# A change to a kernel

A Trainium2 kernel in raw Bass. Each change is traced through the code before it is run; then its result is given, and at the end why.

## The inputs

From the reference program:

~~~python
D_MODEL = 1024
BATCH = 1
SEQ = 512
DEPTH = 1
MIX_WIDTH = D_MODEL
MLSTM_WIDTH = D_MODEL // 2
MLSTM_HEADS = 4
MLSTM_HEAD_DIM = MLSTM_WIDTH // MLSTM_HEADS
CHUNK = 64
CONV_WIDTH = 4
POOL_WIDTH = MIX_WIDTH - MLSTM_WIDTH
POOL_WINDOWS = (2, 4, 8, 16)
POOL_GROUP = POOL_WIDTH // len(POOL_WINDOWS)
N_IN = 4 * MLSTM_WIDTH + 2 * MLSTM_HEADS + POOL_WIDTH
MEM_LEN = 256
XATTN_HEADS = 4
XATTN_HEAD_DIM = D_MODEL // XATTN_HEADS
N_EXPERTS = 16
N_GROUPS = 4
EXPERTS_PER_GROUP = N_EXPERTS // N_GROUPS
TOP_K = 2
D_EXPERT = D_MODEL // 4
MOE_BLOCK = 128
DEEPNORM_ALPHA = (2 * DEPTH) ** 0.25
DEEPNORM_BETA = (8 * DEPTH) ** -0.25
LN_EPS = 1e-5
GRID_W = 64
CTX_LEN = 256
N_MIXERS = 3
HY_ORDER = 2
HY_FILTER_WIDTH = 64
HY_EMB_DIM = 33
HY_INNER_MLPS = 2
HY_DECAY_TARGET = 1e-2
HY_SHORT_DECAY_PCT = 0.3
HY_LONG_DECAY_PCT = 1.5
RW_HEAD_DIM = 64
RW_HEADS = D_MODEL // RW_HEAD_DIM
RW_DECAY_LORA = max(32, int(round(1.8 * D_MODEL ** 0.5 / 32)) * 32)
RW_GN_EPS = 64e-5
def setup_inputs(seed=0):
    out = dict(first_inputs(seed))
    for name, value in second_inputs(seed + 1).items():
        if name != "x":
            out[name + "_2"] = value
    return out
def setup_inputs(seed=0):
    import zlib
    import numpy as np
    out = dict(_drawn_inputs(seed))
    spreads = {}
    factors = {'b_i': 64.0,
     'head_norm_g': 4.231,
     'router_bias': 2.877,
     'ln_moe_b': 2.857,
     'hy_b_in_2': 3.639,
     'hy_conv_b_2': 3.456,
     'hy_f_b1_2': 2.795,
     'hy_f_freq_2': 8.0,
     'hy_b_out_2': 3.732,
     'pool_scale': 3.311}
    for name, (base, spread) in spreads.items():
        noise = np.random.default_rng([zlib.crc32(name.encode()), seed]).standard_normal(out[name].shape)
        drawn = base * np.exp(spread * noise) if base else spread * noise
        out[name] = __import__('jax').numpy.asarray(drawn.astype(out[name].dtype))
    for name, factor in factors.items():
        out[name] = (out[name] * factor).astype(out[name].dtype)
    return out
~~~

## The kernel

This version passes the check below. Parts that the changes do not touch are left out, as marked.

~~~python
from contextlib import ExitStack
import numpy as np
import concourse.bass as bass
from concourse import mybir
P = 128
D = 1024
KD = D // P
S = 512
ST = S // P
MEM = 256
HEADS = 4
DH = 128
XDH = 256
NE = 16
NGRP = 4
FE = 256
FF = 2048
EPG = NE // NGRP
PAIRS = 16
PLACES = PAIRS * 128 - 64
CAP = 64
POOLW = (2, 4, 8, 16)
KEYS = (0, 2, 1, 3)
MIXERS = (4, 5, 6, 7, 0, 1, 2, 3)
HW = 64
EMB = 33
UNIT = 2048
COLS = UNIT // KD
RING = 5
RING1 = 9
RING2 = 16
WHOLE = 12
ALPHA = 2.0 ** 0.25
LN_EPS = 1e-5
MOD_EPS = 1e-6
NEG = -1.0e30
F32 = mybir.dt.float32
F32R = mybir.dt.float32r
ALU = mybir.AluOpType
ACT = mybir.ActivationFunctionType
AX = mybir.AxisListType.X
STREAM = [("mod", 24), ("in", 10), ("mix", 4), ("xkv", 8), ("xq", 4), ("xo", 4), ("hyin", 12), ("hyout", 4)]
BASE = {}
_n = 0
for _name, _units in STREAM:
    BASE[_name] = _n
# ... lines 47 to 53 stand in the diff
IN_ORDER = (0, 1, 2, 3, 4, 5, 8, 9, 6, 7)
MOD_EARLY = 16
MOD_SUMS = 4
SPECTRUM_AT = [(2 * f + 1, 2 * f + 2) for f in range(6)] + [(13, 13), (14, 15)]
def starting_at(p):
    return [f for f, at in enumerate(SPECTRUM_AT) if at[0] == p]
def ending_at(p):
    return [f for f, at in enumerate(SPECTRUM_AT) if at[1] == p]
def split_slot(n):
    return n % RING if n < HYIN_END else HYOUT_SLOT[n - HYIN_END]
def uses_through(u):
    return u + 1 + (MOE1_UNITS if u >= TURN["hyin"] else 0)
def experts_of(p):
    return 1 if p == PAIRS - 1 else 2
# ... lines 68 to 75 stand in the diff
VAT = {}
_n = 0
for _name, _units in VECS:
    VAT[_name] = _n
    _n += _units
NVEC = _n
TWO_PI = 6.283185307179586
PI_HI = 6.28125
PI_LO = TWO_PI - PI_HI
ROUND = 12582912.0
PI_IN = 3.1415925
QUARTERS = 4
QC = D // QUARTERS
CHUNKS = 2 * QUARTERS
HALF = S // 2
def folded_tables():
    n = 2 * S
    t, g = np.arange(HALF), np.arange(HALF)
    even = 2.0 * np.pi * (((2 * t[:, None] + 1) * (2 * g[None, :])) % (2 * n)) / (2 * n)
    odd = 2.0 * np.pi * (((2 * t[:, None] + 1) * (2 * g[None, :] + 1)) % (2 * n)) / (2 * n)
    sine = np.sin(even)
    sine[:, 0] = 1.0 - 2.0 * (t % 2)
    mats = np.stack([np.cos(even), np.cos(odd), sine, np.sin(odd)])
# ... lines 99 to 142 left out
        self.sem, self.n, self.i, self.per, self.first = sem, 0, None, 0, 0
    def at(self, more=0):
# ... lines 145 to 160 left out
def build(nc, ins, out):
    with ExitStack() as ctx:
        def sb(name, shape):
            return ctx.enter_context(nc.sbuf_tensor(name, shape, F32))
        def sem(name):
            return ctx.enter_context(nc.semaphore(name))
        def under(name, shape):
            with nc.sbuf_tensor(name, shape, F32) as tensor:
                return tensor
        def part(name, shape):
            return ctx.enter_context(nc.sbuf_tensor(name, shape, F32R))
        ring = under("ring", [P, WHOLE, UNIT])
# ... lines 173 to 180 left out
        ident = sb("ident", [P, P])
# ... lines 182 to 194 left out
        spill_expert = ctx.enter_context(nc.sbuf_tensor("spill_expert", [1, NE], mybir.dt.int32))
        row_of = ctx.enter_context(nc.sbuf_tensor("row_of", [P, PAIRS], mybir.dt.int32))
# ... lines 197 to 218 left out
        def region(r, at=0, tiles=KD, width=S):
            return arena[:, r, at:at + tiles * width].rearrange("p (k n) -> p k n", k=tiles)
        def low_region(r, at=0, tiles=KD, width=S):
            return arena_low[r][:, at:at + tiles * width].rearrange("p (k n) -> p k n", k=tiles)
        mod_in = [arena[:, 5, UNIT * b:UNIT * b + UNIT].rearrange("p (k n) -> p k n", k=KD) for b in range(2)]
        mod_in.append(ring[:, RING, :].rearrange("p (k n) -> p k n", k=KD))
# ... lines 225 to 247 left out
        k_out = ring[:, RING1, :].rearrange("p (a j n) -> p a j n", a=2, j=4)
        fw3 = ring[:, RING1 + 1, :]
        window = [ring[:, RING1 + 2, 1024 * b:1024 * b + 1024].rearrange("p (k n) -> p k n", k=ST) for b in range(2)]
# ... lines 251 to 266 left out
            return psum.rearrange("p b n -> p (b n)")[:, at:at + 176 * ST].rearrange("p (t n) -> p t n", t=ST)
        u_pad = arena[:, 4, 0:528]
        pool_a = arena[:, 4, 528:1056]
        pool_b = arena[:, 4, 1056:1584]
        rows = [arena[0:HEADS, 4, 1584 + 512 * n:2096 + 512 * n] for n in range(4)]
        mixed = region(5)
        decays = [region(2, 2048 * b, ST) for b in range(2)]
        centred = [region(4, 512 * b, ST, P) for b in range(2)]
        squares = region(4, 1024, ST, P)
        mem_t, k_x = region(3, 0, KD, MEM), region(3, 2048, KD, MEM)
        v_x = region(4, 0, 2, D)
        p_exps = [region(4, 2048, 4, MEM), region(2, 0, 4, MEM)]
        p_t = region(4, 3072, 2)
        def soft(h, t, n):
            return tiny[:, t, 3 * (h % 2) + n:3 * (h % 2) + n + 1]
        q_x, o_x = region(5), region(1)
        mem_high, mem_low = low_region(4, 2048, KD, MEM), low_region(3, 0, KD, MEM)
        x1_low, o_x_low = low_region(2), low_region(1)
        x_tok = region(1, 0, ST, D)
        low_hot, high_hot = region(5, 0, 2 * ST, P), region(5, 1024, 2 * ST, PAIRS)
        picked = [region(3, 0, ST, D), region(4, 0, ST, D)]
        x_blk = [arena[:, 4, D * r:D * r + D] for r in range(2)]
        x_blk_t = [region(4, 2 * D + D * r, KD, P) for r in range(2)]
# ... lines 290 to 295 stand in the diff
        y_places = nc.dram_tensor("y_places", (PLACES, D), F32, kind="Internal").ap()
        moe1_w = ins["moe1"].rearrange("g (m u) p n -> (g m) u p n", u=3)
        pos = region(5)
        h2 = region(4)
        u_hy = [region(1), region(2), region(3)]
        h2_low, z_low = low_region(4), low_region(1)
        fold_table = [arena_low[5][:, UNIT * a:UNIT * a + UNIT].rearrange("p (m k n) -> p m k n", m=4, k=2)
                      for a in range(2)]
        back_table = ring[:, 4, :].rearrange("p (m k n) -> p m k n", m=4, k=2)
        folded = [ring[:, 9, 1024 * b:1024 * b + 1024].rearrange("p (m a n) -> p m a n", m=2, a=2) for b in range(2)]
        zf_high = [arena_low[4][:, 1024 * b:1024 * b + 1024].rearrange("p (a k n) -> p a k n", a=2, k=2)
                   for b in range(2)]
        zf_low = [arena_low[4][:, 2048 + 1024 * b:3072 + 1024 * b].rearrange("p (a k n) -> p a k n", a=2, k=2)
                  for b in range(2)]
        by_kc = [ring[:, 2 * b, :].rearrange("p (j a n) -> p j a n", j=4, a=2) for b in range(2)]
        by_ks = [ring[:, 2 * b + 1, :].rearrange("p (j a n) -> p j a n", j=4, a=2) for b in range(2)]
        k_in = [ring[:, 6 + b, :].rearrange("p (a j n) -> p a j n", a=2, j=4) for b in range(2)]
        forward_np, inverse_np = folded_tables()
        fold_const = [nc.inline_tensor(a, f"fold_table{n}").ap() for n, a in enumerate(parts_of(forward_np))]
        back_const = nc.inline_tensor(inverse_np, "back_table").ap()
        taps_np, signs_np = filter_tables()
        tap_const = [nc.inline_tensor(a, f"tap_table{n}").ap() for n, a in enumerate(parts_of(taps_np))]
        signs_const = nc.inline_tensor(signs_np, "signs").ap()
# ... lines 319 to 328 left out
        moe2_slot = [ring[:, 3, :], ring[:, 4, :]] + [arena[:, 3, UNIT * b:UNIT * b + UNIT] for b in range(2)]
        for u in range(4):
            moe2_slot += [ring[:, HYOUT_SLOT[u], :], ring[:, RING + 1 + (HYIN_END + u) % HIGH, :]]
        moe2_slot += [ring[:, 10, :], ring[:, 11, :]] + [arena[:, 1, UNIT * b:UNIT * b + UNIT] for b in range(2)]
# ... lines 333 to 349 left out
        s_arrived = [sem(f"arrived{r}") for r in range(RING)]
        s_arrived2 = [sem(f"expert_arrived{r}") for r in range(RING2)]
        s_used = sem("units_used")
# ... lines 353 to 395 left out
        s_rstd = sem("rstd")
        s_hn = sem("head_scaled")
        s_turn = sem("head_turned")
        s_ho = sem("head_out")
        s_mix, s_mixe = sem("mix_filled"), sem("mix_emptied")
        s_res = sem("residual_sum")
        s_lnc = sem("ln_centred")
        s_lnq = sem("ln_square")
        s_lnm = sem("ln_scaled")
        s_lno = sem("ln_out")
        s_mem = sem("mem_in")
        s_xe = sem("scores_exp")
        s_xp = sem("probs_ready")
        s_pread = sem("probs_read")
        s_em = sem("den_floor")
        s_ohg = sem("gated_onehots")
        s_aff = sem("affinities")
        s_r0 = sem("logits_shifted")
        s_r1 = sem("logits_exp")
        s_pick = sem("experts_picked")
        s_place = sem("places_known")
        s_spill = sem("spill_experts")
        s_hot = sem("places_parted")
# ... lines 419 to 425 stand in the diff
        s_back = [sem(f"rows_back{t}") for t in range(ST)]
        s_cmb = sem("experts_summed")
        s_spec = sem("last_spectrum_done")
        s_rowv, s_rown = sem("row_inverse_var"), sem("rows_normal")
        s_plast = sem("last_pos_added")
        s_rowe = sem("rows_emptied_by_dve")
        s_pos = sem("pos_in")
        s_px = sem("pos_added")
        s_uc = sem("hy_conv")
        s_tab = sem("fold_tables_in")
        s_kin = [sem(f"spectrum_in{b}") for b in range(2)]
        s_fold = sem("z_folded")
        s_tf, s_te = sem("fold_turned"), sem("fold_emptied")
        s_if, s_ie = sem("inverse_filled"), sem("inverse_emptied")
        s_by = sem("spectrum_products")
        s_fix = sem("spectrum_ends")
        s_k = sem("spectrum_summed")
        s_zb = sem("z_biased")
        s_zu = sem("z_updates")
        s_z1 = sem("z_next")
        s_hyo = [sem(f"hyout_arrived{u}") for u in range(4)]
        s_top = sem("top_ready")
# ... lines 448 to 451 left out
        block = ctx.enter_context(nc.Block())
        @block.sync
        def _(sp):
            used = Count(s_used)
            turn = [0]
            arrived = s_arrived
            def load(src, dst_shape=None):
                slots = len(arrived)
                slot_ = turn[0] % slots
                if used.i is not None or turn[0] >= slots:
                    sp.wait_ge(s_used, used.at(1 - slots))
                dst = moe2_slot[slot_] if arrived is s_arrived2 else ring[:, slot_, :]
                if dst_shape is not None:
                    dst = dst_shape(dst)
                sp.dma_start(dst, src).then_inc(arrived[slot_], 16)
                used.n += 1
                turn[0] += 1
# ... lines 469 to 478 left out
            sp.dma_start(ring[:, 0, 0:half], ins["stream"][BASE["in"]][:, 0:half]).then_inc(s_first, 16)
            sp.dma_start(x[:, 2:4, :], ins["x"][:, 2:4, :]).then_inc(s_x[1], 16)
            sp.dma_start(ring[:, 0, half:UNIT], ins["stream"][BASE["in"]][:, half:UNIT]).then_inc(arrived[0], 16)
            used.n += 1
            turn[0] += 1
# ... lines 484 to 488 left out
            load(ins["stream"][BASE["in"] + 1])
            for dst, src in small:
                sp.dma_start(dst, src).then_inc(s_vec, 16)
            load(ins["stream"][BASE["in"] + 2])
            modulation_in(0)
            load(ins["stream"][BASE["in"] + 3])
            modulation_in(1)
            modulation_in(2)
            load(ins["stream"][BASE["in"] + 4])
            for half in range(2):
                at = slice(HW * half, HW * half + HW)
                sp.dma_start(fvec[at, :], ins["fvecs"]).then_inc(s_net, 16)
                sp.dma_start(fw1[:, at], ins["fw1"]).then_inc(s_net, 16)
                sp.dma_start(fw2[:, :, at], ins["fw2"]).then_inc(s_net, 16)
            sp.dma_start(zfeat, zfeat_const).then_inc(s_net, 16)
            for u in range(RING, 14):
                for n in range(2 * (u - RING) + 3, 2 * (u - RING) + 5):
                    if n <= MOD_EARLY:
                        modulation_in(n)
                load(ins["stream"][BASE["in"] + (IN_ORDER[u] if u < len(IN_ORDER) else u)])
            for u in range(MOD_EARLY + 1, MOD_EARLY + 3):
                modulation_in(u)
            sp.wait_ge(s_ho, HEADS)
            sp.dma_start(mem_t, ins["mem"]).then_inc(s_mem, 16)
            for u in range(16):
                load(ins["stream"][BASE["xkv"] + u])
                if u == 0:
                    for n in range(MOD_EARLY + 3, MOD_EARLY + 6):
                        modulation_in(n)
                if u in (2, 3):
# ... lines 519 to 529 stand in the diff
                sp.wait_ge(s_lno, 2 * KD)
                for a in range(2):
                    sp.dma_start(arena_low[2][:, UNIT * a:UNIT * a + UNIT].bitcast(F32), tap_const[a])\
                        .then_inc(s_tapin, 16)
                for half in range(2):
                    at = slice(HW * half, HW * half + HW)
                    sp.dma_start(fw3[at, :], ins["fw3"][:, UNIT * half:UNIT * half + UNIT]).then_inc(s_tapin, 16)
                sp.dma_start(arena_low[5][:, 3584:3584 + QC].bitcast(F32), signs_const).then_inc(s_tapin, 16)
                window_in(0)
                window_in(1)
            for p in range(PAIRS + 1):
                if p == NE // 2:
                    sp.wait_ge(s_spill, 1)
                if p in (5, 9):
                    q = 2 if p == 5 else 3
# ... lines 545 to 559 stand in the diff
            sp.dma_start(pos, ins["pos"]).then_inc(s_pos, 16)
            sp.wait_ge(s_back[ST - 1], 32)
            for u in range(12):
                load(ins["stream"][BASE["hyin"] + u])
                if u == RING + 1:
                    sp.wait_ge(s_px, ST - 1)
                    sp.wait_ge(s_plast, 1)
                    for a in range(2):
                        sp.dma_start(arena_low[5][:, UNIT * a:UNIT * a + UNIT].bitcast(F32), fold_const[a]).then_inc(s_tab, 16)
            def spectrum_in(i):
                order, q = i // QUARTERS, i % QUARTERS
                sp.dma_start(ring[:, 6 + i % 2, :].rearrange("p (r n) -> p r n", r=8),
                             ins["spectra"][2 * (q // 2) + order, :, :, QC * (q % 2):QC * (q % 2) + QC])\
                    .then_inc(s_kin[i % 2], 16)
            def hyout_in(u):
                sp.dma_start(ring[:, HYOUT_SLOT[u], :], ins["stream"][BASE["hyout"] + u]).then_inc(s_hyo[u], 16)
                used.n += 1
            sp.wait_ge(s_used, uses_through(HYIN_END - 2))
            sp.wait_ge(s_kst, 16 * CHUNKS)
            spectrum_in(0)
            sp.dma_start(ring[:, 4, :], back_const).then_inc(s_tab, 16)
            sp.wait_ge(s_used, uses_through(HYIN_END - 1))
            spectrum_in(1)
# ... lines 583 to 592 left out
            arrived, turn[0] = s_arrived2, 0
            with sp.Fori(0, NE // 2) as i:
                used.enter(i, 48)
                for name in ("w1", "w3"):
                    for k in range(KD):
                        for e in range(2):
                            if name == "w1" and e == 0 and 2 <= k < 6:
                                sp.wait_ge(s_used, uses_through(HYIN_END + k - 2))
                            load(ins[name][2 * i + e, k])
                for k in range(KD):
                    for e in range(2):
                        load(ins["w2"][2 * i + e, k].rearrange("(a p) n -> p a n", a=2),
                             lambda d: d.rearrange("p (a n) -> p a n", a=2))
                used.leave(NE // 2)
# ... lines 607 to 610 left out
        @block.gpsimd
        def _(pool):
            pool.memset(ones[:], 1.0).then_inc(s_const, 1)
            pool.memset(mean_w[:], 1.0 / D).then_inc(s_const, 1)
            pool.memset(ident[:], 0.0).then_inc(s_const, 1)
# ... lines 616 to 621 left out
            pool.affine_select(out=ident[:], in_=ident[:], compare_op=ALU.not_equal, fill=1.0, base=0,
# ... lines 623 to 652 left out
                modulation(u)
            pool.affine_select(out=tri[:], in_=ones[:], compare_op=ALU.is_ge, fill=0.0, base=0,
                               pattern=[[1, P]], channel_multiplier=-1).then_inc(s_const, 1)
            pool.iota(first64[:], pattern=[[CAP, NE]], base=0, channel_multiplier=0,
                      allow_small_or_imprecise_dtypes=True).then_inc(s_const, 1)
            pool.iota(steps64[:], pattern=[[CAP, 8]], base=CAP, channel_multiplier=0,
                      allow_small_or_imprecise_dtypes=True).then_inc(s_const, 1)
            pool.iota(token_no[:], pattern=[[P, ST]], base=0, channel_multiplier=1,
                      allow_small_or_imprecise_dtypes=True).then_inc(s_const, 1)
            def block_in(p):
                held = CAP * experts_of(p)
                pool.indirect_dma_start(x_blk[p % 2][0:held, :], None, x_rows,
                                        bass.IndirectOffsetOnAxis(ap=row_of[0:held, p:p + 1], axis=0))\
                    .then_inc(s_xblk[p % 2], 16)
            def fold_sum(f):
                pool.wait_ge(s_eo, 2 * f + 2)
                pool.tensor_tensor(tap_fold[:, 0], even_odd[:, :, 0:2, :], even_odd[:, :, 2:4, :], ALU.add)\
                    .then_inc(s_folds, 1)
            pool.wait_ge(s_rows, 1)
            pool.wait_ge(s_xrow, 16 * ST)
            block_in(0)
            block_in(1)
# ... lines 675 to 681 stand in the diff
                        fold_sum(f + 1)
            pool.wait_ge(s_spec, 1)
            pool.wait_ge(s_place, 1)
            for r in range(2):
                pool.wait_ge(s_yst[r], 16 * (PAIRS // 2 + r))
            for t in range(ST):
                for k in range(2):
                    pool.indirect_dma_start(picked[k][:, t, :], None, y_places,
                                            bass.IndirectOffsetOnAxis(ap=place_of[:, k, t:t + 1], axis=0))\
                        .then_inc(s_back[t], 16)
            pool.wait_ge(s_pos, 16)
            for t in range(ST - 1):
                at = slice(P * t, P * t + P)
                if t < 2:
                    pool.wait_ge(s_ea, ROWS_BACK + 2 * t + 2)
                else:
                    pool.wait_ge(s_rowe, 2)
                pool.tensor_tensor(x[:, :, at], x[:, :, at], pos[:, :, at], ALU.add).then_inc(s_px, 1)
            for i in range(CHUNKS):
                kc, ks = by_kc[i % 2], by_ks[i % 2]
                pool.wait_ge(s_by, i + 1)
                pool.tensor_copy(kc[0:1, 0, 1, :], ks[0:1, 0, 1, :]).then_inc(s_fix, 1)
# ... lines 704 to 713 left out
        @block.tensor
        def _(pe):
            bk_a = Banks(psum, [0, 1, 2, 3], s_ma, s_ea)
            bk_d = Banks(psum, [4, 5, 6, 7], s_md, s_ed)
            unit_no = Count(s_used)
            turn = [0]
            owed = []
            arrived = s_arrived
            def begin(b):
                if b.filled.i is not None or b.filled.n >= len(b.banks):
                    pe.wait_ge(b.emptied.sem, b.filled.at(1 - len(b.banks)))
                return b.bank()
            def mm(o, lhs, rhs, start, stop, ends=None, tr=False):
                if tr:
                    ins_ = pe.transpose(o, lhs, rhs)
                else:
                    ins_ = pe.matmul(o, lhs, rhs, start=start, stop=stop)
                if ends is not None:
                    ends.filled.inc(ins_)
                elif owed:
                    ins_.then_inc(owed.pop(0), 1)
                return ins_
# ... lines 736 to 741 left out
            def unit():
                slots = len(arrived)
                slot_ = turn[0] % slots
                turns = turn[0] // slots + 1
                v = 16 * turns if unit_no.i is None else unit_no.i * (16 * unit_no.per // slots) + 16 * turns
                pe.wait_ge(arrived[slot_], v)
                turn[0] += 1
                unit_no.n += 1
                return moe2_slot[slot_] if arrived is s_arrived2 else ring[:, slot_, :]
            def used():
                owed.append(s_used)
            def enter(i, rounds, per_units, per_a, per_d):
# ... lines 754 to 756 left out
                return turn[0], rounds
            def leave(entry):
# ... lines 759 to 761 left out
                turn[0] = t0 + unit_no.per * rounds
            low_parts = Count(s_wlo)
            tiles_split = [0]
            def split_unit(wait=True):
# ... lines 766 to 769 left out
                turn[0] += 1
# ... lines 771 to 776 left out
            def project(units, high, low, b, n=S, fresh=0, halves=False, busy=0, then=lambda u: None):
                for u in range(units):
                    if u == 0 and fresh:
                        w = split_unit(not halves)
                        o = [begin(b), begin_next(b)]
                        keep_busy(o[0], busy)
# ... lines 783 to 794 left out
                        used()
# ... lines 796 to 804 left out
                    used()
                    then(u)
            def project_tok(units, high, low, tiles, b, then=lambda u: None):
                for u in range(units):
# ... lines 809 to 815 left out
                    used()
                    then(u)
            def to_tokens(src):
                for t in range(ST):
                    for half in range(2):
                        o = begin(bk_a)
                        for n in range(4):
                            mm(o[:, P * n:P * n + P], src[:, 4 * half + n, P * t:P * t + P], ident[:], True, True,
                               bk_a if n == 3 else None, tr=True)
            def keep_busy(o, n):
                for _ in range(n):
                    mm(o[:, 0:P], ones[:], mean_w[:], True, True)
# ... lines 828 to 830 left out
            def token_means(src, ready, first=0, each=0):
                o = begin(bk_d)
                keep_busy(o, first)
                spare = begin_next(bk_d) if each else None
                for k in range(KD):
                    if k:
                        keep_busy(spare, each)
# ... lines 838 to 841 left out
            def along_rows(stat, ready=lambda: None, first=0):
                o = begin(bk_d)
                keep_busy(o, first)
                ready()
                for t in range(ST):
                    pick = ident[:, 32 * t:32 * t + 1].broadcast_to([P, P])
# ... lines 848 to 855 left out
            def modulation(first, b=bk_a):
                o = begin(b)
                if first < MOD_EARLY:
                    keep_busy(o[:, P:2 * P], 2)
# ... lines 860 to 866 left out
                mm(o[:, 4:5], ident[:], ones[:, 0:1], True, True).then_inc(s_msum, 1)
                mm(o[:, 4:5], ident[:], ones[:, 0:1], True, True, b)
# ... lines 869 to 899 left out
            for n in range(2):
                for t in range(ST):
                    at = HEADS * (ST * n + t)
                    mm(o[:, at:at + HEADS], rows[3 * n][:, P * t:P * t + P], ident[0:HEADS, 0:HEADS],
                       True, True, bk_a if n == 1 and t == ST - 1 else None, tr=True)
# ... lines 905 to 915 left out
            keep_busy(begin(bk_a), 4)
# ... lines 917 to 921 left out
            def largest(h):
                if h:
                    pe.wait_ge(s_exp, ST * h)
                pick = ident[0:HEADS, h:h + 1].broadcast_to([HEADS, P])
# ... lines 926 to 942 left out
            def turned(h):
# ... lines 944 to 946 left out
                for t in range(ST):
                    ins_ = mm(psum[:, 7, P * t:P * t + P], centred[h % 2][:, t, :], ident[:], True, True, tr=True)
# ... lines 949 to 963 left out
            mix_w = [split_unit() for _ in range(2)]
            mix_o = [bk_m.bank(n) for n in range(4)]
            for last in range(2):
                for n in range(4):
# ... lines 968 to 978 left out
                    if last and n % 2 == 1:
                        used()
# ... lines 981 to 1012 left out
            for h in range(HEADS):
# ... lines 1014 to 1017 left out
                for m in range(2):
                    o = begin(bk_a)
                    for t in range(ST):
                        mm(o[:, P * t:P * t + P], p_exp[:, t, P * m:P * m + P], ident[:], True, True,
                           bk_a if t == ST - 1 else None, tr=True)
                owed.append(s_pread)
# ... lines 1024 to 1032 left out
            def router_logits(m, src, ready, b):
                o = begin(b)
                keep_busy(o, 4)
                mm(o[:, 0:NE * ST], ident[:], aff.rearrange("p t e -> p (t e)")[:, 0:NE * ST], True, False)
# ... lines 1037 to 1040 left out
                        mm(o[:, NE * t:NE * t + NE], src[:, k, P * t:P * t + P], router[:, m, k, :], False, last,
                           b if last else None)
            router_logits(0, x, lambda k: pe.wait_ge(s_lno, KD + k + 1), bk_a)
            note["router"] = bk_a.filled.n
            to_tokens(x)
            o = begin(bk_d)
            keep_busy(o, 7)
            pe.wait_ge(s_const, 15)
            pe.wait_ge(s_pick, 1)
            chosen = route[:, 5, :].rearrange("p (t e) -> p t e", e=NE)
            for t in range(ST):
                for t2 in range(t):
                    mm(o[:, NE * t:NE * t + NE], ones[:], chosen[:, t2, :], t2 == 0, False)
                mm(o[:, NE * t:NE * t + NE], tri[:], chosen[:, t, :], t == 0, True)
            for t in range(ST):
                mm(o[:, NE * ST:NE * ST + NE], ones[:], chosen[:, t, :], t == 0, t == ST - 1,
                   bk_d if t == ST - 1 else None)
            o = begin(bk_d)
            keep_busy(o, 24)
            pe.wait_ge(s_hot, 1)
            for n in range(2 * ST):
                mm(o[:, 0:PAIRS], low_hot[:, n, :], high_hot[:, n, :], n == 0, n == 2 * ST - 1,
# ... lines 1063 to 1069 stand in the diff
                    keep_busy(begin(bk_d), 5)
                pe.wait_ge(s_xblk[p % 2], 16 * (p // 2 + 1))
# ... lines 1072 to 1099 stand in the diff
                o = begin(bk_a)
                pe.wait_ge(s_hid, p + 1)
                for j in range(2):
                    mm(o[:, P * j:P * j + held], hid[at, p % 2, P * j:P * j + P], ident[at, at], True, True,
# ... lines 1104 to 1110 stand in the diff
                    for j in range(2):
                        for n in range(2):
                            mm(o[CAP * n:CAP * n + CAP, :], hid_t[p % 2][:, j, 0:CAP],
                               w[0][:, D * j + 512 * n:D * j + 512 * n + 512], j == 0, j == 1,
                               bk_a if j == 1 and n == 1 else None)
                    used()
                    return
                for n in range(2):
                    o = begin(bk_a)
                    for j in range(2):
                        for e in range(experts_of(p)):
                            mm(o[CAP * e:CAP * e + CAP, :], hid_t[p % 2][:, j, CAP * e:CAP * e + CAP],
                               w[e][:, D * j + 512 * n:D * j + 512 * n + 512], j == 0, j == 1,
                               bk_a if j == 1 and e == experts_of(p) - 1 else None)
                for _ in range(experts_of(p)):
                    used()
            def taps(f):
                q, order = f // 2, f % 2
                if f == 0:
                    pe.wait_ge(s_sin, 3)
                    pe.wait_ge(s_tapin, 16 * 5)
                for half in range(2):
                    begin(bk_d)
                    pe.wait_ge(s_ed, bk_d.filled.at(2 - len(bk_d.banks)))
                    o = [bk_d.bank(d) for d in range(2)]
                    for n in range(2):
                        t = 2 * half + n
                        for d in range(2):
                            rows_ = slice(HW * d, HW * d + HW)
                            mm(o[d][:, QC * n:QC * n + QC], net[rows_, P * t:P * t + P],
                               fw3[rows_, D * order + QC * q:D * order + QC * q + QC], True, True,
# ... lines 1142 to 1181 left out
            for p in range(1, PAIRS - 1):
# ... lines 1183 to 1186 left out
                for f, (first, second) in enumerate(SPECTRUM_AT):
                    for odd, at in enumerate((first, second)):
                        if at == p and p < PAIRS - 2:
# ... lines 1190 to 1197 left out
            up(PAIRS - 1)
            spectrum(CHUNKS - 1, 0)
            hidden_turned(PAIRS - 1)
            down(PAIRS - 2)
            down(PAIRS - 1)
            spectrum(CHUNKS - 1, 1)
            owed.append(s_spec)
            sums(CHUNKS - 1)
            for _ in range(PADS):
                o = begin(bk_a)
                mm(o[:, 0:1], ident[:], ones[:, 0:1], True, True)
                mm(o[:, 0:1], ident[:], ones[:, 0:1], True, True, bk_a)
            assert not owed
            arrived, turn[0] = s_arrived, phase_a
            assert bk_a.filled.n == ROWS_BACK, bk_a.filled.n
            def rows_turned(t):
                keep_busy(begin_next(bk_d), 36 if t == 0 else 7)
                pe.wait_ge(s_rown, t + 1)
                for half in range(2):
                    o = begin(bk_a)
                    for j in range(4):
                        n = 4 * half + j
                        mm(o[:, P * j:P * j + P], x_tok[:, t, P * n:P * n + P], ident[:], True, True,
                           bk_a if j == 3 else None, tr=True)
# ... lines 1222 to 1242 left out
            def fold_turned(i):
                pe.wait_ge(s_fold, i + 1)
                for a in range(2):
                    o = begin(bk_t)
                    for k in range(2):
                        for m in range(2):
                            mm(o[:, QC * k + P * m:QC * k + P * m + P], folded[i % 2][:, m, a, P * k:P * k + P],
                               ident[:], True, True, bk_t if k == 1 and m == 1 else None, tr=True)
# ... lines 1251 to 1293 left out
            keep_busy(begin(bk_a), 4)
# ... lines 1295 to 1308 left out
            keep_busy(o, 3)
            read(bk_d)
            for n in range(2):
                mm(o[:, P * n:P * n + P], token_sums[n], ident[:], True, True, bk_d if n else None, tr=True)
            assert bk_a.filled.n == ROOT_ROWS, bk_a.filled.n
            o = begin(bk_a)
            keep_busy(o, 8)
            pe.wait_ge(s_rstd, HEADS + ln_no[0])
            for t in range(ST):
                pick = ident[:, 32 * t:32 * t + 1].broadcast_to([P, P])
                mm(o[:, P * t:P * t + P], pick, ln_stat[:, 1, :], True, True, bk_a if t == ST - 1 else None)
            o = begin(bk_d)
            keep_busy(o, 13)
            pe.wait_ge(s_aff, 1)
            for t in range(ST):
                mm(o[0:NE, P * t:P * t + P], aff[:, t, 0:NE], ident[:], True, True,
                   bk_d if t == ST - 1 else None, tr=True)
            spare = begin(bk_d)
            for half in range(2):
                for t in range(ST):
                    o = begin(bk_a)
                    for n in range(4):
                        k = 4 * half + n
                        if t == 0:
                            keep_busy(spare, 2)
                            pe.wait_ge(s_lno, 3 * KD + k + 1)
                        mm(o[:, P * n:P * n + P], x[:, k, P * t:P * t + P], ident[:], True, True,
                           bk_a if n == 3 else None, tr=True)
            note["h_rows"] = bk_a.filled.n
            o = begin(bk_d)
            keep_busy(o, 2)
            pe.wait_ge(s_top, 1)
            for t in range(ST):
                mm(o[:, NE * t:NE * t + NE], mask_t[:, P * t:P * t + P], ident[0:NE, 0:NE], True, True,
                   bk_d if t == ST - 1 else None, tr=True)
# ... lines 1344 to 1351 left out
            keep_busy(begin(bk_d), 9)
            pe.wait_ge(s_ea, note["h_rows"])
            assert not owed
            arrived, turn[0] = s_arrived2, 0
            note["moe2_a"], note["moe2_d"] = bk_a.filled.n, bk_d.filled.n
            with pe.Fori(0, NE // 2) as i:
# ... lines 1358 to 1361 left out
                for b in (bk_a, bk_d):
# ... lines 1363 to 1365 left out
                    for k in range(KD):
# ... lines 1367 to 1370 left out
                        w = [unit(), unit()]
# ... lines 1372 to 1376 left out
                        used()
                        used()
                for n in range(4):
                    o = begin(bk_d)
                    for j in range(4):
                        f = 4 * n + j
                        mm(o[:, P * j:P * j + P], hid2[:, 0, P * f:P * f + P], ident[:], True, True,
                           bk_d if j == 3 else None, tr=True)
                pe.wait_ge(s_ohg, i + 1)
                for n in range(2):
                    o = begin(bk_a)
                    for j in range(2):
                        mm(o[:, P * j:P * j + P], onehot_g[:, 2 * n + j, :], ident[:], True, True,
                           bk_a if j == 1 else None, tr=True)
# ... lines 1391 to 1394 left out
                for k in range(KD):
                    w = [unit(), unit()]
# ... lines 1397 to 1402 left out
                    used()
                    used()
# ... lines 1405 to 1430 left out
        @block.scalar
        def _(act):
# ... lines 1433 to 1446 left out
            def split(units=1):
                for _ in range(units):
# ... lines 1449 to 1453 left out
                    if n >= HIGH:
                        act.wait_ge(s_used, uses_through(n - HIGH))
                    high_parts.inc(act.activation(w_high[n % HIGH][:], ring[:, split_slot(n), :], ACT.Copy))
# ... lines 1457 to 1478 left out
            def whole(steps):
                for _ in steps:
# ... lines 1481 to 1497 left out
            act.activation(w_high[0][:, 0:half], ring[:, 0, 0:half], ACT.Copy).then_inc(s_fwhi, 1)
# ... lines 1499 to 1502 left out
            high_parts.inc(act.activation(w_high[0][:, half:UNIT], ring[:, 0, half:UNIT], ACT.Copy))
# ... lines 1504 to 1659 left out
            def silu_of(p):
                held = CAP * experts_of(p)
                at = slice(P - held, P) if p == PAIRS - 1 else slice(0, held)
                act.wait_ge(s_md, note["up", p])
                o = psum[:, 4 + (note["up", p] - 1) % 4, :]
                act.activation(silu1[at, p % 2, :], o[0:held, 0:FE], ACT.Silu).then_inc(s_si1, 1)
            def hidden_out(p):
                held = CAP * experts_of(p)
                empty(take()[:, 0:2 * P].rearrange("p (k n) -> p k n", k=2)[:, :, 0:held], hid_t[p % 2][:, :, 0:held])
# ... lines 1669 to 1693 left out
            for p in range(1, PAIRS - 1):
# ... lines 1695 to 1702 left out
                for f, (first, second) in enumerate(SPECTRUM_AT):
                    for odd, at in enumerate((first, second)):
                        if at == p and p < PAIRS - 2:
                            spectrum_out(f, odd)
            silu_of(PAIRS - 1)
            spectrum_out(CHUNKS - 1, 0)
            hidden_out(PAIRS - 1)
            block_out(PAIRS - 2)
            last_block_out(PAIRS - 1)
# ... lines 1712 to 1829 left out
        @block.vector
        def _(dve):
# ... lines 1832 to 1867 left out
            def split(units=1):
                for _ in range(units):
# ... lines 1870 to 1872 left out
                    low_parts.inc(tt(w_low[slot_][:], ring[:, slot_, :], w_high[n % HIGH][:].bitcast(F32),
# ... lines 1874 to 1910 left out
            tt(w_low[0][:, 0:half], ring[:, 0, 0:half], w_high[0][:, 0:half].bitcast(F32), ALU.subtract)\
# ... lines 1912 to 1915 left out
            low_parts.inc(tt(w_low[0][:, half:UNIT], ring[:, 0, half:UNIT], w_high[0][:, half:UNIT].bitcast(F32),
# ... lines 1917 to 2241 left out
            do(tt(high_hot, iota[:, 0:PAIRS].rearrange("p (o j) -> p o j", o=1).broadcast_to([P, 2 * ST, PAIRS]),
                  upper.rearrange("p (n o) -> p n o", o=1).broadcast_to([P, 2 * ST, PAIRS]), ALU.is_equal))
# ... lines 2244 to 2254 left out
            ts(spill_expert[:], spilled[0:1, :], float(NE - 1), ALU.min).then_inc(s_spill, 1)
            done(ts(row_of[:], take()[:, 0:PAIRS], float(S - 1), ALU.min))
# ... lines 2257 to 2266 left out
            def block_turned(p):
                held = CAP * experts_of(p)
                for half in range(2):
                    o = take().rearrange("p (k n) -> p k n", k=4)
                    done(dve.tensor_copy(x_blk_t[p % 2][:, 4 * half:4 * half + 4, 0:held], o[:, :, 0:held]))
# ... lines 2272 to 2347 left out
            for p in range(PAIRS):
                held = CAP * experts_of(p)
                o = take()
                dve.wait_ge(s_si1, p + 1)
                if p < PAIRS - 1:
                    up_part, at = o[:, FE:2 * FE], slice(0, P)
                else:
                    up_part, at = o[CAP:P, 0:FE], slice(CAP, P)
# ... lines 2356 to 2360 left out
                if 0 < p < PAIRS - 1:
# ... lines 2362 to 2440 left out
            for n in range(3 * KD):
# ... lines 2442 to 2452 left out
                if n == 3 * KD - 3:
                    dve.wait_ge(s_uc, KD)
                    dve.wait_ge(s_used, uses_through(HYIN_END - 3))
# ... lines 2456 to 2594 left out
            for _ in range(CAP // 8):
# ... lines 2596 to 2704 left out
def _layout(a):
# ... lines 2706 to 2715 left out
    up = up.reshape(NE, 2, 4, P, 2 * FE).transpose(0, 1, 3, 2, 4).reshape(NE, 2, P, UNIT)
    down = a["w_down"][0].reshape(NE, 2, P, D).transpose(0, 2, 1, 3).reshape(NE, 1, P, UNIT)
    moe1 = np.concatenate([up, down], 1).reshape(NGRP, 3 * EPG, P, UNIT)
    parts = {
        "mod": slabs(a["mod_w_2"][0]), "in": slabs(np.concatenate([w_in[:, :m], w_in[:, m + 8:]], 1)),
        "mix": slabs(a["w_mix_out"][0]), "xkv": slabs(a["w_xkv"][0]), "xq": slabs(a["w_xq"][0]),
        "xo": slabs(a["w_xo"][0]), "hyin": slabs(a["hy_w_in_2"][0]),
# ... lines 2723 to 2733 left out
    return {
        "moe1": moe1,
        "stream": np.concatenate([parts[name] for name, _ in STREAM]),
        "vecs": np.concatenate([cols(vecs[name]) for name, _ in VECS], 1),
# ... lines 2738 to 2748 left out
def kernel(**inputs):
# ... lines 2750 to 2756 left out
    ins = {name[3:]: nc.dram_tensor(name, v.shape, F32, kind="ExternalInput").ap() for name, v in arrays.items()}
    ins["spectra"] = nc.dram_tensor("in_spectra", (4, P, 8, 512), F32, kind="Internal").ap()
# ... lines 2759 to 2763 left out
~~~

## The check

Each version is built for the chip and then run in the instruction-level simulator with its race detector on. The run must end, and the outputs must be finite and agree with the reference within bounds. A version can fail by a data race, a semaphore race, a deadlock, NaN or inf, wrong values, a read of memory that it has not written, or a refusal by the build. The simulator fills memory that was never written with NaN and refuses most reads of bytes that still belong to an earlier tile. The race detector takes semaphore waits and drains, with what follows from them, as order. Queue order serves between TensorE's matmuls and transposes, except in the row-tile case below; on another engine it does not order a compute instruction's write after an earlier compute instruction's read, whatever the distance. It also counts as data races, when nothing orders them, two engines on one PSUM bank and 32-partition quadrant, reads included; two matmuls from different row tiles of one tiling mode into one bank and quadrant; and two Pool instructions in which different Q7 cores both read or both write the same 16 partitions, the cores being counted from each operand's start partition. A wait on an engine's compute instruction covers its earlier compute instructions. Most reads of SBUF or PSUM bytes last written under another tensor's name are refused, padding included.

## Change 1, to the kernel above

~~~diff
--- before.py
+++ after.py
@@ -47,7 +47,19 @@
     _n += _units
 UNITS = _n
 HIGH = 4
-MOE1_UNITS = 6 * PAIRS - 3
+BLOCKS = 2 * PAIRS - 1
+MOE1_UNITS = 2 * BLOCKS
+UP_SLOTS, DOWN_SLOTS = 3, 3
+def moe1_uses():
+    up_at, down_at, n = [], [], 0
+    for p in range(PAIRS + 1):
+        for at, q in ((up_at, p), (down_at, p - 1)):
+            for block in range(2 * q, min(2 * q + 2, BLOCKS)):
+                if block >= 0:
+                    n += 1
+                    at.append(n)
+    return up_at, down_at
+UP_USED, DOWN_USED = moe1_uses()
 HYOUT_SLOT = [5, 0, 1, 2]
 TURN = {name: BASE[name] - BASE["in"] for name, _ in STREAM[1:]}
 HYIN_END = TURN["hyin"] + 12
@@ -68,8 +80,6 @@
 ROWS_BACK = 156
 PADS = 3
 ROOT_ROWS = ROWS_BACK + 2 * ST + 3 * KD + KD
-def first_up(p):
-    return 0 if p == 0 else 6 * p - 2
 VECS = [("conv", 32), ("head_g", 4), ("pool_scale", 4), ("ln_mix_g", 8), ("ln_mix_b", 8), ("ln_x_g", 8),
         ("ln_x_b", 8), ("ln_moe_g", 8), ("ln_moe_b", 8), ("mod_b", 48), ("ln_g2", 16), ("ln_b2", 16),
         ("hy_b_in", 24), ("hy_conv_w", 72), ("hy_conv_b", 24), ("hy_f_bias", 16), ("hy_b_out", 8), ("c", 8)]
@@ -290,6 +300,11 @@
         silu1, hid = region(5, 0, 2, FE), region(5, 2 * FE, 2, FE)
         hid_t = [region(5, 4 * FE + 2 * P * r, 2, P) for r in range(2)]
         y_blk = [arena[:, 5, 6 * FE + D * r:6 * FE + D * r + D] for r in range(2)]
+        def up_slot(block):
+            r = 2 * (block % UP_SLOTS)
+            return ring[:, r:r + 2, :].rearrange("p a n -> p (a n)")
+        def down_slot(block):
+            return ring[:, 2 * UP_SLOTS + block % DOWN_SLOTS, :]
         def row_stat(t, n, width=1):
             return route[:, 1 + t, n:n + width]
         x_rows = nc.dram_tensor("x_rows", (S, D), F32, kind="Internal").ap()
@@ -419,7 +434,8 @@
         s_rows = sem("rows_of_places")
         s_xrow = sem("token_rows_stored")
         s_xblk = [sem(f"block_in{r}") for r in range(2)]
-        s_arrived1 = [sem(f"moe1_arrived{r}") for r in range(RING1)]
+        s_upin = [sem(f"moe1_up_in{r}") for r in range(UP_SLOTS)]
+        s_downin = [sem(f"moe1_down_in{r}") for r in range(DOWN_SLOTS)]
         s_si1 = sem("silu1")
         s_hid = sem("hidden1")
         s_yst = [sem(f"block_out{r}") for r in range(2)]
@@ -519,11 +535,21 @@
                     modulation_in(MOD_EARLY + 4 + u)
             sp.wait_ge(s_used, used.at())
             phase_a = turn[0]
-            arrived, turn[0] = s_arrived1, 0
-            def expert(p, e):
-                if 2 * p + e < NE:
-                    return 2 * p + e
-                return sp.value_load(spill_expert[0:1, 2 * p + e - NE:2 * p + e - NE + 1], min_val=0, max_val=NE - 1)
+            def expert(block):
+                if block < NE:
+                    return block
+                return sp.value_load(spill_expert[0:1, block - NE:block - NE + 1], min_val=0, max_val=NE - 1)
+            def up_in(block):
+                if block >= UP_SLOTS:
+                    sp.wait_ge(s_used, TURN["hyin"] + UP_USED[block - UP_SLOTS])
+                rows_ = moe1_w[expert(block), 0:2].rearrange("u p n -> (u p) n").rearrange("(q s) n -> q (s n)", s=2)
+                sp.dma_start(up_slot(block), rows_).then_inc(s_upin[block % UP_SLOTS], 16)
+                used.n += 1
+            def down_in(block):
+                if block >= DOWN_SLOTS:
+                    sp.wait_ge(s_used, TURN["hyin"] + DOWN_USED[block - DOWN_SLOTS])
+                sp.dma_start(down_slot(block), moe1_w[expert(block), 2]).then_inc(s_downin[block % DOWN_SLOTS], 16)
+                used.n += 1
             def window_in(q):
                 sp.dma_start(window[q % 2], window_const[q]).then_inc(s_win[q % 2], 16)
             def filter_in():
@@ -545,15 +571,13 @@
                     sp.wait_ge(s_tapw, 2 * (q - 1))
                     window_in(q)
                 if p < PAIRS:
-                    who = [expert(p, e) for e in range(experts_of(p))]
-                    for half in range(2):
-                        for e in range(experts_of(p)):
-                            load(moe1_w[who[e], half])
-                if p == 1:
-                    filter_in()
+                    for e in range(experts_of(p)):
+                        if 2 * p + e == UP_SLOTS:
+                            filter_in()
+                        up_in(2 * p + e)
                 if p:
                     for e in range(experts_of(p - 1)):
-                        load(moe1_w[expert(p - 1, e), 2])
+                        down_in(2 * p - 2 + e)
             sp.wait_ge(s_used, used.at())
             arrived, turn[0] = s_arrived, phase_a
             sp.wait_ge(s_back[1], 32)
@@ -675,7 +699,7 @@
             fold_sum(0)
             for p in range(PAIRS):
                 if p + 2 < PAIRS:
-                    pool.wait_ge(s_used, TURN["hyin"] + first_up(p) + 1)
+                    pool.wait_ge(s_used, TURN["hyin"] + UP_USED[2 * p])
                     block_in(p + 2)
                 for f in ending_at(p):
                     if f + 1 < CHUNKS:
@@ -1063,7 +1087,6 @@
                    bk_d if n == 2 * ST - 1 else None)
             assert not owed
             phase_a = turn[0]
-            arrived, turn[0] = s_arrived1, 0
             def block_turned(p):
                 held = CAP * experts_of(p)
                 if p == 0:
@@ -1072,28 +1095,31 @@
                 for half in range(2):
                     o = begin(bk_d)
                     for j in range(4):
-                        k = 4 * half + j
-                        mm(o[:, P * j:P * j + held], x_blk[p % 2][0:held, P * k:P * k + P], ident[0:held, 0:held],
-                           True, True, bk_d if j == 3 else None, tr=True)
+                        for h in range(2):
+                            apart = x_blk[p % 2][0:held, 512 * h + P * j:512 * h + P * j + P]                                .rearrange("t (q s) -> t s q", s=2)[:, half, :]
+                            mm(o[64 * h:64 * h + 64, P * j:P * j + held], apart, ident[0:held, 0:held],
+                               True, True, bk_d if j == 3 and h == 1 else None)
                 note["x_blk", p] = bk_d.filled.n
             def up(p, between=lambda: None):
                 o = begin(bk_d)
                 pe.wait_ge(s_ed, note["x_blk", p])
                 experts = experts_of(p)
+                for e in range(experts):
+                    pe.wait_ge(s_upin[(2 * p + e) % UP_SLOTS], 16 * ((2 * p + e) // UP_SLOTS + 1))
+                w = [up_slot(2 * p + e) for e in range(experts)]
                 for k in range(KD):
-                    if k % 4 == 0:
-                        w = [unit() for _ in range(experts)]
                     for n in range(2):
-                        e, at = (n, 512 * (k % 4)) if experts == 2 else (0, 512 * (k % 4) + FE * n)
+                        e, at = (n, 512 * k) if experts == 2 else (0, 512 * k + FE * n)
                         mm(o[CAP * n:CAP * n + CAP, 0:256 * experts], x_blk_t[p % 2][:, k, CAP * e:CAP * e + CAP],
                            w[e][:, at:at + 256 * experts], k == 0, k == KD - 1,
                            bk_d if k == KD - 1 and n == 1 else None)
-                    if k % 4 == 3:
-                        for _ in range(experts):
-                            used()
                     if k == 3:
                         between()
+                for _ in range(experts):
+                    used()
                 note["up", p] = bk_d.filled.n
+                if p == 0:
+                    keep_busy(begin(bk_d), 2)
             def hidden_turned(p):
                 held = CAP * experts_of(p)
                 at = slice(P - held, P) if p == PAIRS - 1 else slice(0, held)
@@ -1104,7 +1130,9 @@
                        bk_a if j == 1 else None, tr=True)
                 note["hid_t", p] = bk_a.filled.n
             def down(p):
-                w = [unit() for _ in range(experts_of(p))]
+                for e in range(experts_of(p)):
+                    pe.wait_ge(s_downin[(2 * p + e) % DOWN_SLOTS], 16 * ((2 * p + e) // DOWN_SLOTS + 1))
+                w = [down_slot(2 * p + e) for e in range(experts_of(p))]
                 pe.wait_ge(s_ea, note["hid_t", p])
                 if experts_of(p) == 1:
                     o = begin(bk_a)
~~~

### Trace

1. The hunks, in the diff's order.
- Constants: `MOE1_UNITS` goes from 93 to 62; `BLOCKS`=31, `UP_USED` and `DOWN_USED` are new; `first_up` goes.
- Slots: `up_slot` is ring pairs 0-1, 2-3, 4-5; `down_slot` is ring 6, 7, 8.
- Semaphores: `s_upin` (3) and `s_downin` (3) replace `s_arrived1` (9).
- SP: `up_in` and `down_in` replace `load`; `filter_in` moves before block 3.
- Pool: `block_in(p + 2)` waits on `UP_USED[2 * p]`.
- PE: `block_turned` uses 16 identity matmuls on stride-2 columns; `up` waits for whole experts and calls `used()` after the k loop; `up(0)` gains two filler matmuls; `down` waits on `s_downin`.

2. Counts. `moe1_uses` gives up blocks 0,1 → 1,2; up 2,3 → 3,4; down 0,1 → 5,6; up 4,5 → 7,8; down 2,3 → 9,10. In round 15, up 30 is followed by down 28,29, then round 16 gives down 30 = 62. The PE tail reads `up(PAIRS - 1)`, `down(PAIRS - 2)`, `down(PAIRS - 1)`. The removed `6 * p - 2` says that `up(p)` precedes `down(p-1)` in the left-out loop. `TURN["hyin"]` is 10+4+8+4+4 = 30, which is also SP's `used.n` at the start. SP adds 31+31 = 62 and PE owes 62, so the later `uses_through` values agree.

3. Do the new weights meet the right rows of x? The source has row r = 128u + p, folded as r = 2q + s. Partition q = 64h + i therefore holds unit u = h, rows p = 2i + s, and columns 2048s + 512j + f. `_layout` gives unit u, chunk j, row p the model index 512u + 128j + p. So `w[:, 512 * k:]` with k = 4s + j on partition 64h + i is model index 512h + 128j + 2i + s. The transposed side takes `x_blk[..., 512 * h + P * j : ...]`, splits `(q s)`, picks `half`, and writes `o[64 * h:64 * h + 64, P * j:...]`. That is index 512h + 128j + 2i + half on partition 64h + i, copied to k = 4·half + j. The two sides match for k = 0, 5 and 7 alike.

4. Are the new matmuls legal? The stationary operand is [held, 64] fp32 with step 2, the moving one `ident[0:held, 0:held]`, both in SBUF. The output starts at partition 0 or 64, which are column tile positions, and j = 3 ends at column 512, one bank. The product is lhs.T @ ident, so dropping `tr` still turns the block. Each column is written once per partition half; the Trainium skill's PSUM page says a first matmul clears written bits, not data, by bank and quadrant, so h = 1 loses nothing of h = 0. The end signal is on j = 3, h = 1, the last of the bank. DVE copies all 128 partitions over `0:held`, and both halves have written them. For p = 15, K is 64 and both h use row tile 0; no row-tile clash arises. The gather writes every x row that the matmul reads.

5. First overwrite of each ring slot. Before MoE1, SP waits for `used.at()` = 30. Blocks 0, 1, 2 fill 0-5 with no further wait, as the first eight old units did. Slot 5 is also `mod_in[2]`: can a modulation read still be pending? Old unit 5 was written in p = 1 after exactly that same SP wait, before `filter_in`; the order carried into the DMA is unchanged, though the modulation waits themselves are left out. Slots 6, 7, 8 hold the split parts. Old units 6 and 7 came before `filter_in`; now all three come after it and its `s_lno` wait, so the order only gains. Slot 9 (`k_out`) and 10, 11 (`fw3`, `window`) stay outside the new slots.

6. Reuse. `up_in(3)` waits for 31. That increment is owed by `up(0)` after k = 7, so all reads of ring 0-1 precede it. `up_in(16)` waits on `UP_USED[13]`, block 13 of `up(6)`. `up_in(30)` waits on `UP_USED[27]`, of `up(13)`. `down_in(3)` waits on `DOWN_USED[0]` = 5; `down_in(30)` on `DOWN_USED[27]`. PE has already waited on the slot's arrival before it owes a use, so each slot semaphore has one DMA in flight: block 3 takes `s_upin[0]` to 32, and PE waits 16·(3//3+1) = 32. Block 30 gives 176 = 16·11. No partial completion of two DMAs mixes.

7. Does SP wait for a use still in `owed`? `up(1)` needs block 3, so SP needs s_used 31 before `up(1)` emits its first matmul. `owed` is popped only by a matmul without `ends`. `keep_busy(begin(bk_d), 2)` after `up(0)` emits two such, giving 31 and 32. Its bank needs `s_ed` three fills back, which block 0's copies reach, and the next starting group overwrites the filler. For middle p = 6, block 13 needs `UP_USED[10]` of `up(5)`, flushed by `down(4)` at the latest. `down(5)` needs `down_in(11)`, waiting on `DOWN_USED[8]` of `down(4)`, flushed inside `up(6)` at the latest. At the end, block 30's down needs `down(13)`'s uses, flushed in `up(15)` at the latest. `down(15)` owes one, and the tail pops it before `assert not owed`.

8. Pool. Its wait for `up(p)` used to pass halfway through `up(p)` and now passes after it. Can PE need the new gather or fold first? `block_in(p+2)` feeds the turn for p+2, and `fold_sum(f+1)` sits behind the wait at p while its spectrum starts at p+1 at the earliest (f = 6 ends at 13, f = 7 starts at 14). By then the uses have been flushed, by `down(p-1)` at the latest. For p = 0 the fillers do it. The WAR on `x_blk[p % 2]` holds, since `block_turned(p)` precedes every matmul of `up(p)`.

9. `filter_in` now precedes `up_in(3)`. It waits only for `s_lno` 16, reached before the router; `taps(0)` gets its tables without any PE use. Windows at p = 5 and 9 wait for `s_tapw` 2 and 4 with the loads through `up(4)`/`down(3)` and `up(8)`/`down(7)` already issued. `value_load` for block 16 comes after the `s_spill` wait at p = 8.

10. Later phases. PE restores `arrived, turn[0] = s_arrived, phase_a`; `unit_no.n` no longer advances here, yet `unit()` computes from `turn`, `i` and `per`. Hyin loads follow SP's wait for all 92 uses, so the ACT split into slots 6-8 is ordered through arrival. `bk_a` fills are unchanged, so `ROWS_BACK` = 156 stands. Hidden uses of removed names cannot be seen.

11. Weighing. The riskiest access is the reload of ring 0-1 by `up_in(3)` against `up(0)`, together with the owed increment that frees it; the post-loop `used()` and the two fillers close both sides. Layout, counts and slots agree. The forecast is a pass, with residual risk in the left-out loop body.

Verdict before the run: it passes the check (chance of passing: 83 in 100).

### Result

The version passed the check. It also gave the right result on a Trainium2 chip.

## Why change 1 passed

A near version deadlocked:

~~~text
DeadlockException: Deadlock detected!
simulate(): machine quiescent with 42 timeline(s) still parked — deadlock:
  core 0 I-10177: parked on SemWait { wait: SyncWait { sync_type: semaphore, id: 124, ant_name: Some("dve_filled"), wait_mode: sem_ge_imm, wait_value: Some(68), wait_reg: None }, receive_overhead_ns: 11 }
  core 0 I-1306: parked on SemWait { wait: SyncWait { sync_type: semaphore, id: 121, ant_name: Some("units_used"), wait_mode: sem_ge_imm, wait_value: Some(31), wait_reg: None }, receive_overhead_ns: 8 }
[cut]
~~~

From that version to this one:

~~~diff
--- before.py
+++ after.py
@@ -1119,4 +1119,6 @@
                     used()
                 note["up", p] = bk_d.filled.n
+                if p == 0:
+                    keep_busy(begin(bk_d), 2)
             def hidden_turned(p):
                 held = CAP * experts_of(p)
~~~

The place most easily broken is the reload of ring slots 0-1 by `up_in(3)`. It waits for `TURN["hyin"] + UP_USED[0]` = 30 + 1 = 31. PE only queues that increment: `used()` appends to `owed`, and in `mm` the queue is popped by `elif owed:`, so it needs a later matmul that carries no `ends`. The change moved `used()` behind the k loop, so no matmul of `up(0)` is left to carry it. `up(1)` cannot supply one first: it waits for block 3 on `s_upin[0]` ≥ 32, and block 3 is not sent before 31.

`keep_busy(begin(bk_d), 2)` after `up(0)` emits two matmuls without `ends`, which carry 31 and 32.

The near version lacks only that call and its `if p == 0:`. The code between `up(0)` and `up(1)` is left out; that it offers no other carrier in time is inferred from the near version's hang. I-1306 is parked on `units_used` ≥ 31, which is SP's `up_in(3)` or Pool's `block_in(2)`, both of which wait for 31. The message names no engine. I-10177, on `dve_filled` ≥ 68, likely waits for a bank that the stalled PE never fills. The deciding rule comes from the code; the message confirms it. For later rounds, in the order that step 2 infers, `down(p-1)` carries the uses of `up(p)` and `up(p+1)` those of `down(p-1)`, unless an earlier matmul does; the last use, of `down(15)`, is carried in the tail. The pass on the chip is reported separately from the simulator's.

The trace in hindsight. The forecast was right. Step 7 decided it: it asked whether a use could sit in `owed` while SP waits for it, and named the two fillers as what gives 31 and 32. The near run hangs at exactly 31 without them. The recount gives 62 uses, 92 in all after the phase, and 16·11 = 176 for block 30. Steps 2 and 7 rest on the left-out loop for the order of `up` and `down`, and step 10 on unseen uses of removed names. The pass settles these doubts for the simulated run, and the chip result agrees with it.

To carry over. When a semaphore increment is deferred to a later instruction and its request moves behind a loop, find the instruction that carries it and check that it is issued before anything that depends on the waiter.
